# A change to a kernel

A Trainium2 kernel in raw Bass. Each change is traced through the code before it is run; then its result is given, and at the end why.

## The inputs

From the reference program:

~~~python
D_MODEL = 2048
BATCH = 1
SEQ = 256
DEPTH = 1
PLE_DIM = 256
A_HEADS = 16
A_KV_GROUPS = 4
A_REP = A_HEADS // A_KV_GROUPS
HEAD_DIM = 64
A_WIDTH = A_HEADS * HEAD_DIM
A_KV_WIDTH = A_KV_GROUPS * HEAD_DIM
CMP_LEN = 32
CMP_STRIDE = 16
CMP_RATIO = CMP_LEN // CMP_STRIDE
SEL_BLOCK = 64
SEL_TOP_N = 16
WINDOW = 512
Q_BLOCK = 128
FORCE_BONUS = 1000.0
B_WIDTH = D_MODEL // 2
B_GROUPS = 8
B_GROUP_DIM = B_WIDTH // B_GROUPS
B_CHUNK = 128
N_BRANCHES = 2
NEG = -1e30
EPS = 1e-6
IN_SPLITS = [A_WIDTH,
             6 * A_KV_WIDTH,
             3 * A_HEADS,
             A_WIDTH,
             2 * B_WIDTH,
             B_WIDTH,
             N_BRANCHES * D_MODEL]
IN_WIDTH = int(sum(IN_SPLITS))
SPLIT_IDX = [int(c) for c in np.cumsum(IN_SPLITS)[:-1]]
DEPTH_2 = 2
N_META = 16
GRID_W = 64
EPS_2 = 1e-5
N_EVEN = (DEPTH_2 + 1) // 2
N_ODD = DEPTH_2 // 2
SSD_HEAD_DIM = 64
SSD_WIDTH = D_MODEL
SSD_HEADS = SSD_WIDTH // SSD_HEAD_DIM
SSD_GROUPS = 8
SSD_STATE = 128
def setup_inputs(seed=0):
    out = dict(first_inputs(seed))
    for name, value in second_inputs(seed + 1).items():
        if name != "x":
            out[name + "_2"] = value
    return out
def setup_inputs(seed=0):
    import zlib
    import numpy as np
    out = dict(_drawn_inputs(seed))
    spreads = {}
    factors = {'cmp_pe_k': 8.0,
     'cmp_w1_k': 3.673,
     'cmp_w2_k': 3.627,
     'cmp_pe_v': 5.703,
     'ln_v_g': 7.526,
     'ln_v_b': 8.0,
     'sgu_b': 4.974,
     'e_norm_g_2': 3.155,
     'e_conv_b_2': 3.18,
     'e_ssd_norm_g_2': 4.87,
     'e_dw_b_2': 7.323,
     'e_ln_g_2': 8.0,
     'e_ln_b_2': 8.0,
     'o_norm_g_2': 8.0,
     'o_rpb_2': 8.0,
     'final_norm_g_2': 22.166,
     'e_D_2': 37.911}
    for name, (base, spread) in spreads.items():
        noise = np.random.default_rng([zlib.crc32(name.encode()), seed]).standard_normal(out[name].shape)
        drawn = base * np.exp(spread * noise) if base else spread * noise
        out[name] = __import__('jax').numpy.asarray(drawn.astype(out[name].dtype))
    for name, factor in factors.items():
        out[name] = (out[name] * factor).astype(out[name].dtype)
    return out
~~~

## The kernel

This version passes the check below. Parts that the changes do not touch are left out, as marked.

~~~python
from contextlib import ExitStack
import concourse.bass as bass
from concourse import mybir
F = mybir.dt.float32
R = mybir.dt.float32r
ALU = mybir.AluOpType
ACT = mybir.ActivationFunctionType
AX = mybir.AxisListType
ds = bass.ds
P = 128
D = 2048
DT = D // P
S1 = 256
META = 16
T2 = S1 + META
HD = 64
NEG = -1e30
UNITS = 32
HEADS, GROUPS = 16, 4
CMP_LEN, CMP_STRIDE = 32, 16
NC = S1 // CMP_STRIDE - 1
AW = HEADS * HD
PLE = 256
BW = 1024
BG = 8
EPS1 = 1e-6
SH, SG, SN = 32, 8, 128
K5, K31 = 5, 31
EPS2 = 1e-5
GRID = 64
KH, KWIN = 4, 16
C_GATE = AW + 6 * GROUPS * HD
C_ZA = C_GATE + 3 * HEADS
C_UV = C_ZA + AW
C_ZB = C_UV + 2 * BW
C_MERGE = C_ZB + BW
E_Z, E_XS, E_BC, E_DT = 0, D, 2 * D, 3 * D
E_ZB = E_DT + 2 * SH
E_GV = E_ZB + D
E_GG = E_GV + D
(R_NORM, R_FINAL, R_ENORM, R_SSD, R_ONORM, R_FNORM, R_LNG, R_LNB, R_DWB, R_LNV) = range(10)
R_DW = 10
R_CW = R_DW + K31
R_CB = R_CW + 2 * K5
R_META = R_CB + 2
NROW = R_META + META
CH = 2048
RING = 4
SEED = 3
_STREAMS = [("kvc", 1, 4, 2), ("qa", 1, 4, 2), ("qb", 1, 4, 2), ("kvs", 1, 4, 2), ("gate", 0, 1, 1), ("kvw", 1, 4, 2), ("zuz", 8, 32, 16),
            ("merge", 8, 32, 16), ("upa", 2, 8, 8), ("upb", 2, 8, 8), ("ple", 0, 2, 8),
            ("out1", 4, 16, 8), ("pgate", 4, 16, 8),
            ("gv", 4, 16, 8), ("dt", 0, 1, 1), ("gg", 4, 16, 8), ("xs", 4, 16, 8), ("bc", 4, 16, 8),
            ("zb2", 4, 16, 8), ("z2", 4, 16, 8), ("oa", 4, 16, 8), ("ob", 4, 16, 8),
            ("v", 4, 16, 8), ("k", 4, 16, 8), ("q", 4, 16, 8), ("z3", 4, 16, 8), ("o3", 4, 16, 8)]
class Stream:
    def __init__(self, name, its, chunks, pairs, c0, p0):
        self.name, self.its, self.chunks, self.pairs, self.c0, self.p0 = name, its, chunks, pairs, c0, p0
        self.end = c0 + chunks
        self.ppi = pairs // its if its else pairs
ST = {}
_c = _p = 0
for _n, _i, _k, _q in _STREAMS:
    ST[_n] = Stream(_n, _i, _k, _q, _c, _p)
    _c += _k
    _p += _q
CHUNKS = _c
STREAM_OF = [n for n, _, k, _ in _STREAMS for _j in range(k)]
NATURAL = {"gate": 48, "dt": 64}
KIND = [n if n in NATURAL or n == "ple" else "" for n in STREAM_OF]
_SPLITS = [("h1", 4), ("oa1", 4), ("ob1", 4), ("p", 1), ("merged", 4), ("x1", 4), ("h2", 4), ("ya", 4),
           ("yb", 4), ("h3", 4), ("o3", 4)]
SPL = {}
_g = 0
for _n, _k in _SPLITS:
    SPL[_n] = (_g, _k)
    _g += _k
LO_ENGINE = ("dve", "pool")
LO = []
_done = {"dve": 0, "pool": 0}
for _n in STREAM_OF:
    for _h in range(2):
        _who = LO_ENGINE[_h]
        _done[_who] += 1
        LO.append((_who, _done[_who]))
SSD_COLS = [(0, 0, 0, T2, 0), (0, 1, P, T2, 272), (1, 0, 0, P, 416), (1, 1, 0, 2 * P, 544),
            (0, 2, 2 * P, T2, 800), (1, 2, 0, T2, 816)]
TMPC = {"gg": 0, "z2": 8}
class Steps:
    def __init__(self, eng, sem):
        self.eng, self.sem, self.n = eng, sem, 0
    def do(self, ins):
        ins.then_inc(self.sem, 1)
        self.n += 1
    def sync(self, back=0):
        self.eng.wait_ge(self.sem, self.n - back)
def build(nc, A, out):
    with ExitStack() as ctx:
        def sb(name, shape, dt=F):
            return ctx.enter_context(nc.sbuf_tensor(name, shape, dt))
        sems = {}
        def S(name):
            if name not in sems:
                sems[name] = ctx.enter_context(nc.semaphore(name))
            return sems[name]
        raw = [sb(f"raw{i}", [P, CH]) for i in range(RING)]
        whi = [sb(f"whi{i}", [P, CH], R) for i in range(2)]
        wlo = [sb(f"wlo{i}", [P, CH], R) for i in range(2)]
        MH = sb("op_hi", [P, DT, T2], R)
        ML = sb("op_lo", [P, DT, T2], R)
        RES = sb("residual", [P, DT, T2])
        PC = sb("param_cols", [P, DT, NROW])
# ... lines 113 to 123 left out
        AN = 20352
        arena = sb("arena", [P, AN])
        ps = ctx.enter_context(nc.psum_tensor("ps", [P, 8, 512], F))
        def ar(off, *dims):
            n = 1
            for d in dims:
                n *= d
            assert off + n <= AN, (off, dims)
            v = arena[:, off:off + n]
            if len(dims) == 1:
                return v
            names = "abcd"[:len(dims)]
            kw = {names[i]: dims[i] for i in range(len(dims))}
            return v.rearrange(f"p ({' '.join(names)}) -> p {' '.join(names)}", **kw)
        SQX = ar(16724, 2, 4, T2)
        xnat = ar(0, 2, D)
        PR = ar(11392, D)
        qkvT = ar(0, 20, S1)
        Vn = ar(5120, 2, 2, S1)
        KX = ar(6144, 4, S1)
# ... lines 144 to 146 left out
        DM = ar(19860, 384)
        ON = ar(11392, 2, AW)
# ... lines 149 to 151 left out
        KB = ar(18900, 2, NC, CMP_LEN)
        VCB = ar(14400, 2, 512)
        Pc = ar(15424, 2, HEADS, NC)
        PcT = ar(15904, 2, 2, P)
        BC = ar(16416, 2, HEADS, NC)
        MC = ar(16896, 2, HEADS, NC)
        KCD = ar(17376, GROUPS, NC)
        VCN = ar(17440, S1)
# ... lines 160 to 166 left out
        ZA = ar(13440, 8, S1)
        UV = ar(15488, 16, S1)
        Vv = ar(17536, 8, S1)
        ZB = ar(7168, 8, S1)
        SQv = ar(9216, 8, S1)
        VN = ar(9216, 2, 8, P)
        SGB = ar(6144, 8, P)
        WS = ar(0, 8, P)
        WST = ar(1024, 8, P)
        SGB2 = ar(19584, 2, S1)
        GA = ar(2048, 16, S1)
        GB = ar(9216, 16, S1)
# ... lines 179 to 182 left out
        PH, PL = MH[:, 0:2, 0:S1], ML[:, 0:2, 0:S1]
        GU = ar(0, DT, T2)
        XBC = ar(4352, 32, T2)
        XS = ar(4352, DT, T2)
        ZB2 = ar(8704, DT, T2)
        q = 13056
        ROWS = ar(q, 2, 2, 2, T2)
        TRI = ar(q, 2, 3, T2)
        q += 2176
        SEG = ar(q, 2, 1088)
        q += 2176
        CBM = ar(q, 1088)
        q += 1088
        XST = ar(q, 2, T2)
        BS = ar(q + 2 * T2, T2)
        q += 3 * T2
        XNAT = ar(q, 3, S1)
        assert q + 768 <= AN
        CSUM = sb("conv_sum", [P, T2])
        dtN = sb("dt_nat", [P, 3, 2 * SH])
        cN = sb("cum_nat", [P, 3, 2 * SH])
        sp = [ar(15240 + 192 * i, 3, 2 * SH) for i in range(6)]
        aN = ar(15240 + 192 * 6, 3, 2 * SH)
        alog = ar(15240 + 192 * 7, 2 * SH)
        dtb = ar(15240 + 192 * 7 + 64, 2 * SH)
        CF = ar(13056 + 4352, 2, T2)
        TMP = ar(16724, 2, 2, T2)
        CS = ar(20080, T2)
        ACC = ar(16180, 2, T2)
        KT = ar(0, DT, T2)
        VO = ar(4352, 3, D)
        QO = ar(10496, DT, S1)
        q = 14592
        BIAS = ar(q, 2, 2, T2)
        SO = ar(q + 4 * T2, 2, 2, T2)
        q += 8 * T2
        PT1 = ar(q, 2, S1)
        PT2 = ar(q + 512, S1)
        QS = ar(q + 768, 2, S1)
        KS = ar(q + 1280, 2, T2)
        MW = ar(q + 1824, GRID)
        TAB = ar(14592, 7, P)
        onat = ar(0, 2, D)
        XF = ar(4352, DT, S1)
        tab_dram = nc.dram_tensor("rpb_table", [SH, 7, P], F, kind="Internal").ap()
        bias_dram = nc.dram_tensor("bias_by_column", [SH, GRID, 7, GRID], F, kind="Internal").ap()
        cum_dram = nc.dram_tensor("cum_rows", [2 * SH, T2], F, kind="Internal").ap()
        W_in = A["w_in"][0].rearrange("(t p) n -> p t n", p=P)
        W_ein = A["e_w_in_2"][0].rearrange("(t p) n -> p t n", p=P)
        W_eout = A["e_w_out_2"][0].rearrange("(t p) n -> p t n", p=P)
        W_oin = A["o_w_in_2"][0].rearrange("(t p) n -> p t n", p=P)
        W_oout = A["o_w_out_2"][0].rearrange("(t p) n -> p t n", p=P)
        W_up = {k: A[f"w_up_{k}"][0].rearrange("(t p) n -> p t n", p=P) for k in "ab"}
# ... lines 236 to 238 left out
        SRC = {"kvc": (W_in, AW, 0), "qa": (W_in, 0, 0), "qb": (W_in, AW // 2, 0),
               "kvs": (W_in, AW + 512, 0), "kvw": (W_in, AW + 1024, 0), "zuz": (W_in, C_ZA, 0),
               "merge": (W_in, C_MERGE, 0), "upa": (W_up["a"], 0, 0), "upb": (W_up["b"], 0, 0),
               "out1": (W_out, 0, 0), "pgate": (W_pg, 0, 0), "gv": (W_ein, E_GV, 0),
               "gg": (W_ein, E_GG, 0), "xs": (W_ein, E_XS, 0), "bc": (W_ein, E_BC, 0),
               "z2": (W_ein, E_Z, 0), "zb2": (W_ein, E_ZB, 0), "oa": (W_eout, 0, 0),
               "ob": (W_eout, 0, DT), "v": (W_oin, 2 * D, 0), "k": (W_oin, D, 0), "q": (W_oin, 0, 0),
               "z3": (W_oin, 3 * D, 0), "o3": (W_oout, 0, 0)}
# ... lines 247 to 250 left out
        hi_ready, half_done = S("hi_ready"), S("half_done")
        lo_sem = {"dve": S("lo_dve"), "pool": S("lo_pool")}
        acc_free = S("acc_free")
        src_ready, mh_ready, ml_ready = S("src_ready"), S("mh_ready"), S("ml_ready")
        def half_view(buf, c, n):
            name = STREAM_OF[c]
            if name in NATURAL:
                w = 8 * NATURAL[name]
                return buf[:, n * w:(n + 1) * w]
            if name == "ple":
                return buf[:, :].rearrange("p (t n) -> p t n", t=2)[:, :, 512 * n:512 * n + 512]
            return buf[:, :].rearrange("p (t n) -> p t n", t=8)[:, :, P * n:P * n + P]
        def lo_wait(eng, c, n):
            who, count = LO[2 * c + n]
            eng.wait_ge(lo_sem[who], count)
        def raw_free(eng, c):
            for who in ("dve", "pool"):
                counts = [LO[2 * c + n][1] for n in range(2) if LO[2 * c + n][0] == who]
                if counts:
                    eng.wait_ge(lo_sem[who], max(counts))
        def load_chunk(sp_eng, s, i, dst, src):
            c = s.c0 + i
            if c >= RING:
                raw_free(sp_eng, c - RING)
            sp_eng.dma_start(dst, src).then_inc(landed[c % RING], 16)
        def load_stream(sp_eng, name, between=None):
            s = ST[name]
            w, col, row = SRC[name]
            per = s.chunks // s.pairs
            for i in range(s.chunks):
                r = row + 8 * (i % per)
                at = col + 256 * (i // per)
                load_chunk(sp_eng, s, i, wide[(s.c0 + i) % RING], w[:, r:r + 8, at:at + 256])
                if between is not None:
                    between(i)
        def split_hi(act, c, n):
            if c >= CHUNKS:
                return
            if n == 0:
                act.wait_ge(landed[c % RING], 16 * (c // RING + 1))
            if c >= 2:
                same = KIND[c] == KIND[c - 2]
                act.wait_ge(half_done, 2 * c + n - 3 if same else 2 * c - 2)
            nc.scalar.activation(half_view(whi[c % 2], c, n), half_view(raw[c % RING], c, n), ACT.Copy).then_inc(hi_ready, 1)
        def split_lo(eng, kind, c, n):
            if c >= CHUNKS or LO[2 * c + n][0] != kind:
                return
            own = nc.vector if kind == "dve" else nc.gpsimd
            eng.wait_ge(hi_ready, 2 * c + n + 1)
            own.tensor_tensor(half_view(wlo[c % 2], c, n), half_view(raw[c % RING], c, n), half_view(whi[c % 2], c, n).bitcast(F),
                              ALU.subtract).then_inc(lo_sem[kind], 1)
        def halves(eng, kind, c):
            for n in range(2):
                if kind == "act":
                    split_hi(eng, c, n)
                else:
                    split_lo(eng, kind, c, n)
        def pair_wait(eng, s, j):
            eng.wait_ge(half_done, 2 * (s.c0 + (j + 1) * s.chunks // s.pairs))
        def stream_side(eng, kind, name, evac=None, extra=None):
            s = ST[name]
            per = s.chunks // s.pairs
            for i in range(s.chunks):
                halves(eng, kind, s.c0 + i + 2)
                if (i + 1) % per == 0 and evac is not None:
                    j = i // per
                    pair_wait(eng, s, j)
                    evac(j, (s.p0 + j) % 2)
                if extra is not None:
                    extra(i)
        def multiply(pe, s, i, n, NT, off=0, tile0=0, need=None):
            cpp = s.chunks // s.pairs
            c = s.c0 + i
            j = i // cpp
            b = 2 * ((s.p0 + j) % 2)
            if n == 0 and i % cpp == 0 and s.p0 + j >= 2:
                pe.wait_ge(acc_free, s.p0 + j - 1)
            lo_wait(pe, c, n)
            for k in range(8):
                t = tile0 + 8 * (i % cpp) + k
                if need is not None and n == 0 and j == 0:
                    g0, groups = SPL[need]
                    per = 8 * cpp // groups
                    if (t - tile0) % per == 0:
                        pe.wait_ge(ml_ready, g0 + (t - tile0) // per + 1)
                wh = hi8[c % 2][:, k, n * P:(n + 1) * P]
                wl = lo8[c % 2][:, k, n * P:(n + 1) * P]
                xh, xl = MH[:, t, off:off + NT], ML[:, t, off:off + NT]
                o = ps[:, b + n, 0:NT]
                nc.tensor.matmul(o, wh, xh, start=(i % cpp == 0 and k == 0), stop=False)
                nc.tensor.matmul(o, wh, xl, start=False, stop=False)
                mm = nc.tensor.matmul(o, wl, xh, start=False, stop=(i % cpp == cpp - 1 and k == 7))
            mm.then_inc(half_done, 1)
        def stream_pe(pe, name, NT=S1, off=0, tile0=0, need=None, lo=0, hi=None):
            s = ST[name]
            for i in range(lo, s.chunks if hi is None else hi):
                for n in range(2):
                    multiply(pe, s, i, n, NT, off, tile0, need)
# ... lines 349 to 364 left out
        def pairof(par):
            return slice(2 * par, 2 * par + 2)
        def split_op_act(act, name, src, hi, per, free_at=0, only=None):
            g0, n = SPL[name]
            if free_at:
                act.wait_ge(half_done, 2 * free_at)
            for g in range(n) if only is None else [only]:
                act.wait_ge(src_ready, g0 + g + 1)
                nc.scalar.activation(hi(g), src(g), ACT.Copy).then_inc(mh_ready, 1)
        def split_op_dve(dve, name, src, hi, lo, g):
            g0, n = SPL[name]
            dve.wait_ge(mh_ready, g0 + g + 1)
            nc.vector.tensor_tensor(lo(g), src(g), hi(g).bitcast(F), ALU.subtract).then_inc(ml_ready, 1)
        def op(t, NT, n=4, tile0=0, off=0):
            return lambda g: t[:, tile0 + n * g:tile0 + n * (g + 1), off:off + NT]
        norm_sq, norm_sqfree = S("norm_sq"), S("norm_sqfree")
        norm_half, norm_ms, norm_rt = S("norm_half"), S("norm_ms"), S("norm_rt")
        NORM = {n: i for i, n in enumerate(["h1", "fin1", "h2", "ya", "cf", "h3", "fin2"])}
        def norm_act(act, name, src, NT, by_group=None):
            e = NORM[name]
            for g in range(4):
                if by_group is not None:
                    act.wait_ge(by_group, g + 1)
                if e or g >= 2:
                    act.wait_ge(norm_sqfree, 4 * e + g - 1)
                nc.scalar.activation(SQX[:, g % 2, :, 0:NT], src(g), ACT.Square).then_inc(norm_sq, 1)
            act.wait_ge(norm_ms, e + 1)
            nc.scalar.activation(rstd[:, 0:NT], ms[:, 0:NT], ACT.Sqrt).then_inc(norm_rt, 1)
        def norm_pe(pe, name, NT, bank=4):
            e = NORM[name]
            for g in range(4):
                pe.wait_ge(norm_half, 4 * e + g + 1)
                for t in range(2):
                    mm = nc.tensor.matmul(ps[:, bank, 0:NT], ones[:, :], SQX[:, g % 2, t, 0:NT],
                                          start=(g == 0 and t == 0), stop=(g == 3 and t == 1))
                mm.then_inc(norm_sqfree, 1)
        def norm_dve(dve, v, name, NT, eps, bank=4, width=D):
            e = NORM[name]
            for g in range(4):
                dve.wait_ge(norm_sq, 4 * e + g + 1)
                nc.vector.tensor_tensor(SQX[:, g % 2, 0:2, 0:NT], SQX[:, g % 2, 0:2, 0:NT], SQX[:, g % 2, 2:4, 0:NT],
                                        ALU.add).then_inc(norm_half, 1)
            dve.wait_ge(norm_sqfree, 4 * e + 4)
            nc.vector.tensor_scalar(ms[:, 0:NT], ps[:, bank, 0:NT], 1.0 / width, eps, ALU.mult,
                                    ALU.add).then_inc(norm_ms, 1)
            dve.wait_ge(norm_rt, e + 1)
            v.do(nc.vector.reciprocal(rstd[:, 0:NT], rstd[:, 0:NT]))
            v.sync()
# ... lines 413 to 466 left out
            def load_rows(G):
                for hp in range(2):
                    sp_eng.wait_ge(S("rows_used"), G * 4 + (2 * hp - 2 + SEED))
                    src = bass.AP(cum_dram.tensor, G * (4 * T2) + hp * 2 * T2,
                                  [[0, P], [SH * T2, 2], [T2, 2], [1, T2]])
                    nc.sync.dma_start(ROWS[:, hp], src).then_inc(S(f"rows_landed_{hp}"), 16)
# ... lines 473 to 475 left out
            def load_bias(G):
                for e in range(2):
                    sp_eng.wait_ge(S("bias_used"), G * 2 + (e - 1 + SEED))
                    for qt in range(2):
                        for r in range(2):
                            row = KH - 1 - 2 * qt - r
                            src = bias_dram[ds(G * 2 + e, 1), :, row:row + KH, :].rearrange("a q j c -> (a q) (j c)")
                            dst = BIAS[GRID * r:GRID * (r + 1), e, qt, META:T2]
                            nc.sync.dma_start(dst, src).then_inc(S(f"bias_landed_{e}"), 16)
# ... lines 485 to 492 left out
        @block.gpsimd
        def _(pool):
            g = Steps(pool, S("pool_step"))
            def side(name):
                stream_side(pool, "pool", name)
            def one(name, chunks=1):
                for i in range(chunks):
                    halves(pool, "pool", ST[name].c0 + i + 2)
            def diag(t, cmp, step):
                nc.gpsimd.affine_select(out=t[:, :], in_=ones[:, :], compare_op=cmp, fill=0.0, base=0,
                                        pattern=[[step, P]], channel_multiplier=-step).then_inc(S("consts_ready"), 1)
# ... lines 504 to 513 left out
            def zero_w1(j):
                g.do(nc.gpsimd.memset(W1[j], 0.0))
                g.do(nc.gpsimd.memset(W2[j], 0.0))
                g.sync()
                pool.sem_inc(S("w1_zeroed"), 1)
            zero_w1(0)
            halves(pool, "pool", 0)
            halves(pool, "pool", 1)
            pool.wait_ge(S("pc_ready"), 4)
            zero_w1(1)
            side("kvc")
            side("qa")
            pool.wait_ge(ml_ready, sum(SPL["h1"]))
            dci = dc_i.bitcast(mybir.dt.int32).rearrange("p (a n) -> p a n", a=2)
            g.do(nc.gpsimd.iota(dci, pattern=[[P, 2], [-CMP_STRIDE, NC]], base=-(CMP_LEN - 1), channel_multiplier=1))
# ... lines 529 to 562 left out
            for n in ("gg", "xs", "bc", "zb2", "z2", "oa", "ob", "v"):
                side(n)
            pool.wait_ge(S("bias_stored"), 7 * 16)
            pool.wait_ge(ml_ready, sum(SPL["h3"]))
            g.do(nc.gpsimd.memset(BIAS, 0.0))
            g.do(nc.gpsimd.memset(MW, 0.0))
# ... lines 569 to 580 left out
            def add_mask(G):
                for e in range(2):
                    pool.wait_ge(S(f"bias_landed_{e}"), G * 64 + 64)
                    for qt in range(2):
                        b = BIAS[:, e, qt, META:T2].rearrange("p (j c) -> p j c", j=KH)
                        ins = nc.gpsimd.tensor_tensor(b, b, MW.unsqueeze(1).to_broadcast([P, KH, GRID]), ALU.add)
                    ins.then_inc(S("bias_ready"), 1)
# ... lines 588 to 595 left out
        def _(act):
            a = Steps(act, S("act_step"))
            def side(name, evac=None, **kw):
                stream_side(act, "act", name, evac, **kw)
            def one(name, chunks=1):
                for i in range(chunks):
                    halves(act, "act", ST[name].c0 + i + 2)
            def tiles(dst, j):
                return dst[:, 2 * j:2 * j + 2, :]
            def copy_to(dst, fn, NT, scale=1.0):
                def evac(j, par):
                    nc.scalar.activation(tiles(dst, j), ps[:, pairof(par), 0:NT], fn,
                                         scale=scale).then_inc(acc_free, 1)
                return evac
            def via_tmp(fn, name, NT):
                def evac(j, par):
                    if TMPC[name] + j >= 2:
                        act.wait_ge(S("tmp_used"), TMPC[name] + j - 1)
                    nc.scalar.activation(TMP[:, par, :, 0:NT], ps[:, pairof(par), 0:NT], fn).then_inc(acc_free, 1)
                return evac
# ... lines 616 to 620 left out
            def load_w1(j):
                act.wait_ge(S("w1_zeroed"), j + 1)
                nm = "kv"[j]
                for half in range(2):
                    o = slice(HD * half, HD * (half + 1))
                    nc.scalar.dma_start(W1[j][o, :, HD * half:HD * (half + 1)],
                                        A[f"cmp_w1_{nm}"][0].rearrange("l d e -> d l e")).then_inc(S(f"w1_landed_{nm}"), 16)
                    nc.scalar.dma_start(W2[j][o, HD * half:HD * (half + 1)], A[f"cmp_w2_{nm}"][0]).then_inc(S(f"w1_landed_{nm}"), 16)
                    nc.scalar.dma_start(peT[o, j, :], A[f"cmp_pe_{nm}"][0].rearrange("l d -> d l"),
                                        allow_slow_non_contiguous=True).then_inc(S(f"w1_landed_{nm}"), 16)
            def silu_hidden(j):
                act.wait_ge(S("hid_summed"), j + 1)
                if j:
                    act.wait_ge(S("kc_psum"), 1)
                nc.scalar.activation(hid, ps[:, 4, 0:2 * NC].rearrange("p (a n) -> p a n", a=2),
                                     ACT.Silu).then_inc(S("hid_ready"), 1)
# ... lines 637 to 659 left out
            def kvw_extra(i):
                if i == 2:
                    act.wait_ge(S("pct_psum"), 1)
                    nc.scalar.activation(PcT[0:120], ps[0:120, 6, :].rearrange("p (a b n) -> p a b n", a=2, b=2),
                                         ACT.Copy).then_inc(S("pct_ready"), 1)
# ... lines 665 to 670 left out
            def zuz_to(j):
                t = 2 * j
                dst = ZA[:, t:t + 2] if t < 8 else UV[:, t - 8:t - 6] if t < 24 else ZB[:, t - 24:t - 22]
                pair_wait(act, zu, j)
                nc.scalar.activation(dst, ps[:, pairof((zu.p0 + j) % 2), 0:S1], ACT.Copy).then_inc(acc_free, 1)
            def attn_exp(U):
                b = U % 2
                act.wait_ge(S("a_negmax"), U + 1)
                if U >= 2:
                    act.wait_ge(S("a_ptpsum"), U - 1)
                nc.scalar.activation(Eb[:, b, 0:P], SCb[:, b, 0:P], ACT.Exp, bias=small[:, 2 * b:2 * b + 1],
                                     accum_out=small[:, 8 + 2 * b:9 + 2 * b])
                nc.scalar.activation(Eb[:, b, P:384], SCb[:, b, P:384], ACT.Exp, bias=small[:, 2 * b + 1:2 * b + 2],
                                     accum_out=small[:, 9 + 2 * b:10 + 2 * b]).then_inc(S("a_exp"), 1)
# ... lines 685 to 752 left out
            def pgate(j, par):
                nc.scalar.activation(tiles(G2, j), ps[:, pairof(par), 0:S1], ACT.Sigmoid).then_inc(acc_free, 1)
# ... lines 755 to 771 left out
            side("xs")
            act.wait_ge(acc_free, ST["bc"].p0)
            def silu_xs(j, par):
                x = XS[:, 2 * j:2 * j + 2, :]
                nc.scalar.activation(x, x, ACT.Silu).then_inc(S("xbc_ready"), 1)
            side("bc", silu_xs)
            act.wait_ge(acc_free, ST["zb2"].p0)
            for half in range(2):
                bc = XBC[:, 16 + 8 * half:24 + 8 * half, :]
                nc.scalar.activation(bc, bc, ACT.Silu).then_inc(S("xbc_ready"), 1)
            act.wait_ge(S("xbc_ready"), 10)
            s = ST["zb2"]
            def zb2_to(G):
                def evac(par):
                    dst = ZB2.rearrange("p (h i) n -> p i h n", h=2)[:, ds(G + 0, 1)].rearrange("p a h n -> p (a h) n")
                    nc.scalar.activation(dst, ps[:, pairof(par), 0:T2], ACT.Copy).then_inc(acc_free, 1)
                return evac
            for it in range(SG // 2):
                for gg in range(2):
                    G = 2 * it + gg
# ... lines 792 to 824 left out
            norm_act(act, "cf", op(GU, T2), T2, S("cf_centred"))
            act.wait_ge(half_done, 2 * ST["oa"].end)
            for gq in range(5):
                if gq < 4:
# ... lines 829 to 850 left out
                    def soft_exp(e, n):
                        act.wait_ge(S("n_negmax"), n)
                        for qt in range(2):
                            ins = nc.scalar.activation(SO[:, e, qt, :], SO[:, e, qt, :], ACT.Exp, bias=small[:, 16 + 2 * e + qt:17 + 2 * e + qt],
                                                       accum_out=small[:, 20 + 2 * e + qt:21 + 2 * e + qt])
                        ins.then_inc(S("n_exp"), 1)
                    def pair_done(h):
                        if h % 4 == 3:
                            j = 2 * it + h // 4
                            pair_wait(act, s, j)
                            z3_to(j, (s.p0 + j) % 2)
                        halves(act, "act", s.c0 + 4 * it + h // 2 + 2)
# ... lines 863 to 879 left out
        def _(dve):
            v = Steps(dve, S("dve_step"))
            V = nc.vector
            def side(name, evac=None, **kw):
                stream_side(dve, "dve", name, evac, **kw)
            def one(name, chunks=1):
                for i in range(chunks):
                    halves(dve, "dve", ST[name].c0 + i + 2)
            def tl(j, base=0):
                return slice(base + 2 * j, base + 2 * j + 2)
# ... lines 890 to 903 left out
            dve.wait_ge(S("pc_ready"), 4)
            V.tensor_copy(RES[:, :, 0:META], PC[:, :, R_META:NROW]).then_inc(S("meta_ready"), 1)
            norm_dve(dve, v, "h1", S1, EPS1)
            apply_dve(dve, v, "h1", op(RES, S1, off=META), R_NORM, S1)
            def blocks(j):
                dve.wait_ge(S(f"w1_landed_{'kv'[j]}"), 96)
                if j:
                    dve.wait_ge(S("hid_summed"), 1)
                for half in range(2):
                    src = qkvT[:, 8 + 2 * j + half, :]
                    win = bass.AP(src.tensor, src.offset, [src.ap[0], [CMP_STRIDE, NC], [1, CMP_LEN]])
                    ins = V.tensor_tensor(KB[:, half], win, peT[:, j:j + 1, :].to_broadcast([P, NC, CMP_LEN]), ALU.add)
                ins.then_inc(S("kb_ready"), 1)
# ... lines 917 to 936 left out
                def heads_of(t):
                    return t.rearrange("p a (h e) n -> p a h e n", e=2)[:, :, :, e, :]
# ... lines 939 to 945 left out
            def swap_halves(br, t):
                src = qkvT[:, 12 + 4 * br + t, :]
                V.tensor_copy(KX[0:HD, 2 * br + t, :], src[HD:P])
                V.tensor_copy(KX[HD:P, 2 * br + t, :], src[0:HD]).then_inc(S("kx_ready"), 1)
# ... lines 950 to 973 left out
            def attn_soft(U):
                b, h = U % 2, 4 * (U // 8) + U % 8 // 2
                dve.wait_ge(S("a_scores"), U + 1)
                if U >= 2:
                    dve.wait_ge(S("a_exp"), U - 1)
                V.scalar_tensor_tensor(out=SCb[:, b, :], in0=DM, scalar=nslopes[:, h:h + 1], in1=ps[:, 4 + b, 0:384],
                                       op0=ALU.mult, op1=ALU.add).then_inc(S("a_biased"), 1)
                dve.wait_ge(S("a_biased"), U + 1)
                V.tensor_reduce(small[:, 2 * b:2 * b + 1], SCb[:, b, 0:P], AX.X, ALU.max, negate=True)
                V.tensor_reduce(small[:, 2 * b + 1:2 * b + 2], SCb[:, b, P:384], AX.X, ALU.max, negate=True).then_inc(S("a_negmax"), 1)
# ... lines 984 to 1009 left out
            for m in range(mg.chunks):
# ... lines 1011 to 1021 left out
                if m == 4:
                    dve.wait_ge(S("v_var"), 1)
                    V.tensor_scalar(ms[:, 0:S1], ps[:, 5, 0:S1], 1.0 / BW, EPS1, ALU.mult, ALU.add).then_inc(S("v_ms"), 1)
                if m == 5:
                    dve.wait_ge(S("v_rt"), 1)
# ... lines 1027 to 1038 left out
                if m == 8:
                    v.sync()
                    for t in range(8):
                        V.tensor_scalar(Vv[:, t, :], Vv[:, t, :], PC[:, 8 + t, R_LNV:R_LNV + 1], None, ALU.add).then_inc(S("v_normed"), 1)
                if m in (11, 12):
                    dve.wait_ge(S("sgb_landed"), 16)
# ... lines 1045 to 1065 left out
            def up_a(j, par):
                g_ = GA[:, tl(j), :]
                V.tensor_tensor(g_, g_, ps[:, pairof(par), 0:S1], ALU.mult).then_inc(acc_free, 1)
            def up_b(j, par):
                gb = GB[:, tl(j), :]
                ga = GA[:, tl(j), :]
                V.tensor_tensor(gb, gb, ps[:, pairof(par), 0:S1], ALU.mult).then_inc(acc_free, 1)
                dve.wait_ge(acc_free, ST["upb"].p0 + j + 1)
                v.do(V.tensor_tensor(ga, ga, gb, ALU.add))
# ... lines 1075 to 1085 left out
            def add_res(NT, off=0, name=None):
                def evac(j, par):
                    r = RES[:, tl(j), off:off + NT]
                    ins = V.tensor_tensor(r, r, ps[:, pairof(par), 0:NT], ALU.add).then_inc(acc_free, 1)
                return evac
            side("out1", add_res(S1, META))
# ... lines 1092 to 1095 left out
            def ple_add(j, par):
                t = tl(j)
                dve.wait_ge(acc_free, ST["pgate"].p0 + j + 1)
                v.do(V.tensor_tensor(PLEb[:, t, :], PLEb[:, t, :], G2[:, t, :], ALU.mult))
                v.sync()
                v.do(V.tensor_tensor(RES[:, t, META:T2], RES[:, t, META:T2], PLEb[:, t, :], ALU.add))
            side("pgate", ple_add)
            v.sync()
            dve.sem_inc(S("x2_ready"), 1)
            norm_dve(dve, v, "fin1", S1, EPS1)
            for t in range(DT):
                ins = V.scalar_tensor_tensor(out=RES[:, t, META:T2], in0=RES[:, t, META:T2], scalar=PC[:, t, R_FINAL:R_FINAL + 1],
                                             in1=rstd[:, 0:S1], op0=ALU.mult, op1=ALU.mult)
                if t % 4 == 3:
# ... lines 1110 to 1114 left out
            def times(dst, name, NT, per=2, base=0):
                s = ST[name]
                def evac(j, par):
                    dve.wait_ge(acc_free, s.p0 + j + 1)
                    d = dst[:, tl(j), 0:NT]
                    V.tensor_tensor(d, d, TMP[:, par, :, 0:NT], ALU.mult).then_inc(S("tmp_used"), 1)
                return evac
# ... lines 1122 to 1128 left out
            v.do(V.tensor_tensor(sp[0][:, 0:2, :], ps[:, b, 0:128].rearrange("p (a n) -> p a n", a=2),
                                 dtb.unsqueeze(1).to_broadcast([P, 2, 2 * SH]), ALU.add))
            v.do(V.tensor_tensor(sp[0][0:META, 2, :], ps[0:META, b, 128:192], dtb[0:META], ALU.add))
            v.sync()
            dve.sem_inc(acc_free, 1)
            dve.sem_inc(S("dtr_ready"), 1)
            for i in range(3):
                for d, tri in enumerate((triF, triB)):
# ... lines 1137 to 1142 left out
            dve.wait_ge(S("sp_exp"), 2)
            v.do(V.tensor_scalar(sp[2], sp[1], 2.0, None, ALU.add))
            v.sync()
            v.do(V.reciprocal(sp[2], sp[2]))
# ... lines 1147 to 1152 left out
            for k in range(8, 0, -1):
                v.sync()
                v.do(V.scalar_tensor_tensor(out=sp[4], in0=sp[4], scalar=1.0 / (2 * k + 1), in1=sp[3], op0=ALU.add, op1=ALU.mult))
            v.sync()
            v.do(V.scalar_tensor_tensor(out=sp[4], in0=sp[4], scalar=1.0, in1=sp[2], op0=ALU.add, op1=ALU.mult))
            v.do(V.tensor_scalar(sp[5], sp[0], 0.0, None, ALU.max))
            v.sync()
            v.do(V.scalar_tensor_tensor(out=dtN[:, :, :], in0=sp[4], scalar=2.0, in1=sp[5], op0=ALU.mult, op1=ALU.add))
            v.sync()
            v.do(V.scalar_tensor_tensor(out=aN, in0=dtN[:, :, :], scalar=-1.0, in1=alog.unsqueeze(1).to_broadcast([P, 3, 2 * SH]),
                                        op0=ALU.mult, op1=ALU.mult))
            v.sync()
            dve.sem_inc(S("a_nat_ready"), 1)
            side("gg", times(GU, "gg", T2))
            dve.wait_ge(S("tmp_used"), TMPC["gg"] + 8)
            for d in range(2):
                dve.wait_ge(S("cum_psum"), d + 1)
                V.tensor_copy(CF[0:SH, d, :], ps[0:SH, 4 + d, 0:T2]).then_inc(S("cum_rows_ready"), 1)
            def conv5(name, half):
                def evac(j, par):
                    def col(k, c):
                        return PC[:, 2 * j + k, c:c + 1]
                    x = [ps[:, 2 * par + k, 0:T2] for k in range(2)]
                    o = [XBC[:, 16 * half + 2 * j + k, :] for k in range(2)]
                    for k in range(2):
                        v.do(V.tensor_scalar(o[k], x[k], col(k, R_CW + 4 + half), col(k, R_CB + half), ALU.mult, ALU.add))
                    for tap in (0, 1, 3, 4):
                        d = tap - 2
                        lo, hi = max(0, -d), T2 - max(0, d)
                        for k in range(2):
                            last = tap == 4 and k == 1
                            v.sync(0 if last else 1)
                            ins = V.scalar_tensor_tensor(out=o[k][:, lo:hi], in0=x[k][:, lo + d:hi + d], scalar=col(k, R_CW + 2 * tap + half),
                                                         in1=o[k][:, lo:hi], op0=ALU.mult, op1=ALU.add)
                            if last:
                                ins.then_inc(acc_free, 1)
                            else:
                                v.do(ins)
                return evac
            def conv31(tile, part):
                x = GU[:, tile, :]
                mid = K31 // 2
                def w(tap):
                    return PC[:, tile, R_DW + tap:R_DW + tap + 1]
                if part == 0:
                    v.sync()
                    v.do(V.memset(ACC[:, 1, T2 - 1:T2], 0.0))
                    v.do(V.tensor_scalar(ACC[:, 0, :], x, w(mid), PC[:, tile, R_DWB:R_DWB + 1],
                                         ALU.mult, ALU.add))
                    v.do(V.tensor_scalar(ACC[:, 1, 0:T2 - 1], x[:, 1:T2], w(mid + 1), None, ALU.mult))
                taps = [k for k in range(K31) if k not in (mid, mid + 1)]
                cuts = (0, 6, 14, 22, 29)
                for n in range(cuts[part], cuts[part + 1]):
                    d = taps[n] - mid
                    lo, hi = max(0, -d), T2 - max(0, d)
                    v.sync(1)
                    v.do(V.scalar_tensor_tensor(out=ACC[:, n % 2, lo:hi], in0=x[:, lo + d:hi + d], scalar=w(taps[n]), in1=ACC[:, n % 2, lo:hi],
                                                op0=ALU.mult, op1=ALU.add))
                if part == 3:
                    v.sync()
                    v.do(V.tensor_tensor(x, ACC[:, 0, :], ACC[:, 1, :], ALU.add))
                    v.sync()
                    v.do(V.tensor_tensor(CSUM[:, :], CSUM[:, :], x, ALU.add))
            def conv_tile(base):
                return lambda i: conv31(base + i // 4, i % 4)
            v.do(V.memset(CSUM[:, :], 0.0))
            side("xs", conv5("xs", 0), extra=conv_tile(0))
            dve.wait_ge(S("cn_psum"), 1)
            v.do(V.tensor_copy(cN[:, 0:2, :], ps[:, 6, 0:128].rearrange("p (a n) -> p a n", a=2)))
            v.do(V.tensor_copy(cN[0:META, 2, :], ps[0:META, 6, 128:192]))
            v.sync()
            dve.sem_inc(S("tri_free"), 1)
            side("bc", conv5("bc", 1), extra=conv_tile(4))
            dve.wait_ge(acc_free, ST["zb2"].p0)
            v.sync()
            dve.wait_ge(S("d_landed"), 32)
            def seg(G, h):
                b, hp = h % 2, h // 2
                dve.wait_ge(S(f"rows_landed_{hp}"), G * 16 + 16)
                dve.wait_ge(S("y_psum"), G * 4 + (h - 1 + SEED))
                for i, (d, st, lo, hi, at) in enumerate(SSD_COLS):
                    n = P if st < 2 else META
                    ins = V.tensor_scalar(SEG[0:n, b, at:at + hi - lo], ROWS[0:n, hp, d, h % 2, lo:hi],
                                          cN[0:n, st, ds(G * 4 + (SH * d + h), 1)], 0.0, ALU.subtract, ALU.min)
                ins.then_inc(S("seg_ready"), 1)
            def weigh(G, h, cols=SSD_COLS):
                b = h % 2
                if cols[0] == SSD_COLS[0]:
                    dve.wait_ge(S("seg_exp"), G * 4 + (h + 1))
                    dve.sem_inc(S("rows_used"), 1)
                for i, (d, st, lo, hi, at) in enumerate(cols):
                    n = P if st < 2 else META
                    sg = SEG[0:n, b, at:at + hi - lo]
                    ins = V.scalar_tensor_tensor(out=sg, in0=sg, scalar=dtN[0:n, st, ds(G * 4 + (SH * d + h), 1)],
                                                 in1=CBM[0:n, at:at + hi - lo], op0=ALU.mult, op1=ALU.mult)
                if cols[-1] == SSD_COLS[-1]:
                    ins.then_inc(S("w_ready"), 1)
            def y_tile(G, k):
                dve.wait_ge(S("y_psum"), G * 4 + (2 * k + 2 + SEED))
                t = ds(G * 2 + k, 1)
                xt = XS[:, t, :].rearrange("p a n -> p (a n)")
                V.scalar_tensor_tensor(out=xt, in0=xt, scalar=Dcol[:, t], in1=ps[:, 4 + k, 0:T2],
                                       op0=ALU.mult, op1=ALU.add).then_inc(S("y_used"), 1)
            dve.wait_ge(S("xbc_ready"), 10)
            for it in range(SG // 2):
                for gg in range(2):
                    G = 2 * it + gg
                    seg(G, 0)
                    seg(G, 1)
                    def masked_cb(cols):
                        for d, st, lo, hi, at in cols:
                            n = P if st < 2 else META
                            dlo, dn = P * st, n
                            src = ps[0:n, (6, 7, 5)[st], :]
                            m = (triF, triB)[d]
                            if hi - lo > dn:
                                rest = (lo + dn, hi) if d == 0 else (lo, dlo)
                                V.tensor_copy(CBM[0:n, at + rest[0] - lo:at + rest[1] - lo], src[:, rest[0]:rest[1]])
                            v.do(V.tensor_tensor(CBM[0:n, at + dlo - lo:at + dlo - lo + dn], src[:, dlo:dlo + dn], m[0:n, 0:dn], ALU.mult))
                        v.sync()
                    dve.wait_ge(S("cb_psum"), G * 2 + 1)
# ... lines 1274 to 1291 left out
            apply_dve(dve, v, "ya", op(XS, T2), R_SSD, T2, dst=op(XS, T2))
            side("oa", add_res(T2), extra=conv_tile(12))
            dve.wait_ge(S("zb2_silu"), 1)
            v.sync()
            dve.sem_inc(S("conv31_done"), 1)
            dve.wait_ge(S("cf_sum"), 1)
            v.do(V.tensor_scalar(ms[:, :], ps[:, 5, 0:T2], 1.0 / D, None, ALU.mult))
# ... lines 1299 to 1303 left out
            for gq in range(6):
                if gq < 4:
                    for t in range(4 * gq, 4 * gq + 4):
                        ins = V.scalar_tensor_tensor(out=GU[:, t, :], in0=GU[:, t, :], scalar=PC[:, t, R_LNG:R_LNG + 1], in1=rstd[:, :],
                                                     op0=ALU.mult, op1=ALU.mult)
                    ins.then_inc(S("cf_scaled"), 1)
# ... lines 1310 to 1323 left out
            def stage(it, h):
                half, e, G, H = slice(HD * (h % 2), HD * (h % 2) + HD), h % 2, 4 * it + h // 2, 8 * it + h
                dve.wait_ge(S("n_scores"), H + (SEED - 1))
                V.tensor_scalar(QS[0:HD, e, :], QO[half, ds(G + 0, 1), :].rearrange("p a n -> p (a n)"), 1.0, None, ALU.mult)
                V.tensor_scalar(KS[0:HD, e, :], KT[half, ds(G + 0, 1), :].rearrange("p a n -> p (a n)"), 1.0, None, ALU.mult) \
                    .then_inc(S("n_staged"), 1)
            def soft(it, h):
                e, H = h % 2, 8 * it + h
                dve.wait_ge(S("n_scores"), H + (1 + SEED))
                dve.wait_ge(S("bias_ready"), H + 1)
                dve.wait_ge(S("n_ptpsum"), H + (SEED - 1))
                V.tensor_tensor(SO[:, e], BIAS[:, e], ps[:, 4:6, 0:T2], ALU.add).then_inc(S("bias_used"), 1)
                dve.wait_ge(S("bias_used"), H + (1 + SEED))
                V.tensor_reduce(small[:, 16 + 2 * e:18 + 2 * e], SO[:, e], AX.X, ALU.max, negate=True).then_inc(S("n_negmax"), 1)
            def acc(it, h):
                e, H, G = h % 2, 8 * it + h, 4 * it + h // 2
                dve.wait_ge(S("n_exp"), H + 1)
# ... lines 1341 to 1382 left out
        def _(pe):
            T = nc.tensor
# ... lines 1385 to 1403 left out
            def hidden(j):
                pe.wait_ge(S("kb_ready"), j + 1)
                for l in range(CMP_LEN):
                    mm = T.matmul(ps[:, 4, 0:2 * NC].rearrange("p (a n) -> p a n", a=2), W1[j][:, l, :], KB[:, :, :, l],
                                  start=(l == 0), stop=(l == CMP_LEN - 1))
                mm.then_inc(S("hid_summed"), 1)
# ... lines 1410 to 1549 left out
            for i in range(2):
# ... lines 1551 to 1553 left out
                for j in range(4):
# ... lines 1555 to 1566 left out
                    if j % 2 == 1:
                        pe.wait_ge(S("ple_psum"), pr + 1)
                        pe.sem_inc(half_done, 1)
            stream_pe(pe, "out1", need="merged")
            stream_pe(pe, "pgate", need="x1")
            norm_pe(pe, "fin1", S1)
            norm_pe(pe, "h2", T2)
            stream_pe(pe, "gv", NT=T2, need="h2")
            natural(pe, "dt", [(0, P), (P, P), (2 * P, META)], 2 * SH)
            stream_pe(pe, "gg", NT=T2)
            pe.wait_ge(S("a_nat_ready"), 1)
            for d in range(2):
                for i in range(3):
                    n = P if i < 2 else META
                    mm = T.matmul(ps[0:SH, 4 + d, 0:T2], aN[0:n, i, SH * d:SH * d + SH], TRI[0:n, d, i, :], start=(i == 0), stop=(i == 2))
                mm.then_inc(S("cum_psum"), 1)
            stream_pe(pe, "xs", NT=T2)
            pe.wait_ge(S("cum_rows_ready"), 2)
            for d in range(2):
                for i in range(3):
                    n = P if i < 2 else META
                    mm = T.transpose(ps[0:n, 6, 64 * i + SH * d:64 * i + SH * d + SH], CF[0:SH, d, P * i:P * i + n], ident[0:SH, 0:SH])
            mm.then_inc(S("cn_psum"), 1)
            stream_pe(pe, "bc", NT=T2)
            s = ST["zb2"]
            for it in range(SG // 2):
                for gg in range(2):
                    G = 2 * it + gg
                    multiply(pe, s, 2 * G, 0, T2)
                    pe.wait_ge(S("staged"), G + 1)
                    def cb(i):
                        n = P if i < 2 else META
                        return T.matmul(ps[0:n, (6, 7, 5)[i], 0:T2], BS[:, P * i:P * i + n], CS, start=True, stop=True)
                    cb(0)
                    cb(1).then_inc(S("cb_psum"), 1)
                    pe.wait_ge(S("y_used"), G * 2 + SEED)
                    for i in range(3):
                        n = P if i < 2 else META
                        for k in range(2):
                            o = ps[0:n, 4, 256 * i + P * k:256 * i + P * k + P] if i < 2 else ps[0:n, 5, P * k:P * k + P]
                            mm = T.transpose(o, XST[:, k, P * i:P * i + n], ident[:, :])
                    mm.then_inc(S("x_psum"), 1)
                    pe.wait_ge(S("xnat_ready"), G + 1)
                    cb(2).then_inc(S("cb_psum"), 1)
                    for h in range(4):
                        for i in {0: (1,), 2: (2, 3)}.get(h, ()):
                            multiply(pe, s, 2 * G + i // 2, i % 2, T2)
                        pe.wait_ge(S("w_ready"), G * 4 + (h + 1))
                        o = HD * (h % 2)
                        for i, (d, st, lo, hi, at) in enumerate(SSD_COLS):
                            n = P if st < 2 else META
                            mm = T.matmul(ps[o:o + HD, 4 + h // 2, lo:hi], XNAT[0:n, st, HD * h:HD * h + HD], SEG[0:n, h % 2, at:at + hi - lo],
                                          start=(i == 0), stop=(i == len(SSD_COLS) - 1))
                        mm.then_inc(S("y_psum"), 1)
            stream_pe(pe, "z2", NT=T2)
            norm_pe(pe, "ya", T2)
            stream_pe(pe, "oa", NT=T2, need="ya")
            pe.wait_ge(S("conv31_done"), 1)
            mm = T.matmul(ps[:, 5, 0:T2], ones[:, :], CSUM[:, :], start=True, stop=True)
# ... lines 1626 to 1643 left out
            def n_scores(it, h):
                e, H = h % 2, 8 * it + h
                pe.wait_ge(S("n_staged"), H + 1)
                pe.wait_ge(S("bias_used"), H + SEED)
                for qt in range(2):
                    mm = T.matmul(ps[:, 4 + qt, 0:T2], QS[0:HD, e, P * qt:P * qt + P], KS[0:HD, e, :], start=True, stop=True)
                mm.then_inc(S("n_scores"), 1)
            def n_transposes(it, h):
                e, H = h % 2, 8 * it + h
                pe.wait_ge(S("n_exp"), H + 1)
                pe.wait_ge(S("n_pt"), H + SEED)
                pe.wait_ge(S("n_acc"), H + SEED)
                for qt in range(2):
                    for kt in range(3):
                        n = P if kt < 2 else META
                        o = ps[0:n, 6, S1 * kt + P * qt:S1 * kt + P * qt + P] if kt < 2 else ps[0:n, 7, P * qt:P * qt + P]
                        mm = T.transpose(o, SO[:, e, qt, P * kt:P * kt + n], ident[:, :])
                mm.then_inc(S("n_ptpsum"), 1)
            def n_sums(it, h):
                e, H, G = h % 2, 8 * it + h, 4 * it + h // 2
                pe.wait_ge(S("n_pt"), H + (1 + SEED))
                for qt in range(2):
                    for kt in range(3):
                        n = P if kt < 2 else META
                        w = PT1[:, kt, P * qt:P * qt + P] if kt < 2 else PT2[0:META, P * qt:P * qt + P]
                        at = S1 + 128 * e + HD * qt
                        mm = T.matmul(ps[:, 7, at:at + HD], w, VO[0:n, kt, ds(G * P + HD * e, HD)],
                                      start=(kt == 0), stop=(kt == 2))
                mm.then_inc(S("n_pv"), 1)
# ... lines 1673 to 1697 left out
_INS = ["x", "p", "norm_g", "w_in", "cmp_pe_k", "cmp_w1_k", "cmp_w2_k", "cmp_pe_v", "cmp_w1_v", "cmp_w2_v", "ln_v_g",
# ... lines 1699 to 1702 left out
def kernel(**inputs):
# ... lines 1704 to 1708 left out
    for name in _INS:
        a = np.ascontiguousarray(inputs[name])
        arrays[f"in_{name}_dram"] = a
        aps[name] = nc.dram_tensor(f"in_{name}_dram", a.shape, mybir.dt.from_np(a.dtype), kind="ExternalInput").ap()
    out = nc.dram_tensor("out_0_dram", (1, S1, D), F, kind="ExternalOutput").ap()
# ... lines 1714 to 1717 left out
~~~

## The check

Each version is built for the chip and then run in the instruction-level simulator with its race detector on. The run must end, and the outputs must be finite and agree with the reference within bounds. A version can fail by a data race, a semaphore race, a deadlock, NaN or inf, wrong values, a read of memory that it has not written, or a refusal by the build. The simulator fills memory that was never written with NaN and refuses most reads of bytes that still belong to an earlier tile.

## Change 1, to the kernel above

~~~diff
--- before.py
+++ after.py
@@ -75,12 +75,12 @@
 for _n, _k in _SPLITS:
     SPL[_n] = (_g, _k)
     _g += _k
-LO_ENGINE = ("dve", "pool")
+LO_ENGINE = {"xs": "pool", "bc": "pool", "oa": "pool"}
 LO = []
 _done = {"dve": 0, "pool": 0}
 for _n in STREAM_OF:
     for _h in range(2):
-        _who = LO_ENGINE[_h]
+        _who = LO_ENGINE.get(_n, "dve")
         _done[_who] += 1
         LO.append((_who, _done[_who]))
 SSD_COLS = [(0, 0, 0, T2, 0), (0, 1, P, T2, 272), (1, 0, 0, P, 416), (1, 1, 0, 2 * P, 544),
@@ -208,7 +208,6 @@
         CF = ar(13056 + 4352, 2, T2)
         TMP = ar(16724, 2, 2, T2)
         CS = ar(20080, T2)
-        ACC = ar(16180, 2, T2)
         KT = ar(0, DT, T2)
         VO = ar(4352, 3, D)
         QO = ar(10496, DT, S1)
@@ -1191,26 +1190,27 @@
                 return evac
             def conv31(tile, part):
                 x = GU[:, tile, :]
+                acc = [ps[:, 5, 0:T2], ps[:, 7, 0:T2]]
                 mid = K31 // 2
                 def w(tap):
                     return PC[:, tile, R_DW + tap:R_DW + tap + 1]
                 if part == 0:
                     v.sync()
-                    v.do(V.memset(ACC[:, 1, T2 - 1:T2], 0.0))
-                    v.do(V.tensor_scalar(ACC[:, 0, :], x, w(mid), PC[:, tile, R_DWB:R_DWB + 1],
+                    v.do(V.memset(acc[1][:, T2 - 1:T2], 0.0))
+                    v.do(V.tensor_scalar(acc[0], x, w(mid), PC[:, tile, R_DWB:R_DWB + 1],
                                          ALU.mult, ALU.add))
-                    v.do(V.tensor_scalar(ACC[:, 1, 0:T2 - 1], x[:, 1:T2], w(mid + 1), None, ALU.mult))
+                    v.do(V.tensor_scalar(acc[1][:, 0:T2 - 1], x[:, 1:T2], w(mid + 1), None, ALU.mult))
                 taps = [k for k in range(K31) if k not in (mid, mid + 1)]
                 cuts = (0, 6, 14, 22, 29)
                 for n in range(cuts[part], cuts[part + 1]):
                     d = taps[n] - mid
                     lo, hi = max(0, -d), T2 - max(0, d)
                     v.sync(1)
-                    v.do(V.scalar_tensor_tensor(out=ACC[:, n % 2, lo:hi], in0=x[:, lo + d:hi + d], scalar=w(taps[n]), in1=ACC[:, n % 2, lo:hi],
+                    v.do(V.scalar_tensor_tensor(out=acc[n % 2][:, lo:hi], in0=x[:, lo + d:hi + d], scalar=w(taps[n]), in1=acc[n % 2][:, lo:hi],
                                                 op0=ALU.mult, op1=ALU.add))
                 if part == 3:
                     v.sync()
-                    v.do(V.tensor_tensor(x, ACC[:, 0, :], ACC[:, 1, :], ALU.add))
+                    v.do(V.tensor_tensor(x, acc[0], acc[1], ALU.add))
                     v.sync()
                     v.do(V.tensor_tensor(CSUM[:, :], CSUM[:, :], x, ALU.add))
             def conv_tile(base):
@@ -1223,6 +1223,8 @@
             v.sync()
             dve.sem_inc(S("tri_free"), 1)
             side("bc", conv5("bc", 1), extra=conv_tile(4))
+            v.sync()
+            dve.sem_inc(S("conv_banks_free"), 1)
             dve.wait_ge(acc_free, ST["zb2"].p0)
             v.sync()
             dve.wait_ge(S("d_landed"), 32)
@@ -1594,6 +1596,8 @@
                     G = 2 * it + gg
                     multiply(pe, s, 2 * G, 0, T2)
                     pe.wait_ge(S("staged"), G + 1)
+                    if G == 0:
+                        pe.wait_ge(S("conv_banks_free"), 1)
                     def cb(i):
                         n = P if i < 2 else META
                         return T.matmul(ps[0:n, (6, 7, 5)[i], 0:T2], BS[:, P * i:P * i + n], CS, start=True, stop=True)
~~~

### Trace

1. The hunks, in order.
 - `LO_ENGINE`/`_who`: the owner of each low half changes from "by half index" to "by stream". `xs`, `bc` and `oa` go to Pool and every other stream goes to DVE. Touches `LO`, `lo_dve`, `lo_pool`, `wlo`.
 - `ACC = ar(16180, 2, T2)` is deleted.
 - `conv31`: `acc = [ps[:, 5, 0:T2], ps[:, 7, 0:T2]]` replaces `ACC`. Touches PSUM banks 5 and 7, in a memset, two `tensor_scalar`, 29 `scalar_tensor_tensor` and the closing `tensor_tensor`.
 - After `side("bc", ...)`: `v.sync()` and an increment of the new semaphore `conv_banks_free`.
 - PE `zb2` loop: at `G == 0`, a wait for `conv_banks_free` >= 1 before `cb(0)`.

2. Are the low-half counts still consistent? `kvc` has 4 chunks, so `LO[0..7]` is now ("dve",1) to ("dve",8), where before it was dve 1, pool 1, dve 2, and so on. `split_lo` returns on `LO[2 * c + n][0] != kind`, and otherwise increments `lo_sem[kind]` once. Each count is assigned in stream order, the order in which each engine's `halves` calls run. `multiply` uses `lo_wait(pe, c, n)`, which looks up the same table. `raw_free` takes the maximum count per owner: for a DVE-only chunk it finds counts for `dve` and none for `pool`, and `if counts` skips the latter. For chunk 0 it waits `lo_dve` >= 2. The table agrees with itself.

3. Who owns the chunks at a stream's edge? During `gg`, i=14 and i=15 call `halves` for c0+16 and c0+17, which are `xs` chunks 0 and 1. DVE skips them and Pool's `side(n)` over ("gg","xs",...) takes them. During `bc`, i=14 and i=15 reach `zb2` 0 and 1. Pool skips, and DVE's `side("bc", ...)` takes both halves. The last `oa` chunks reach `ob`, again DVE. Every half printed has one owner.

4. Can `wlo[c % 2]` be overwritten early now that writers alternate between engines? The writer waits `hi_ready` >= 2c+n+1. ACT raised that only after `half_done` >= 2c+n-3, or 2c-2 on a change of kind. Half (c-2, n) has index 2(c-2)+n, so its completion count is 2c+n-3. PE has therefore finished reading the old low half, and had waited for its writer. The chain writer, PE, ACT, new writer orders it.

5. Does DVE's second half create a cycle in the `zb2` loop? For chunk 2G+2, n=1, DVE needs `hi_ready`, which needs PE's `multiply(pe, s, 2 * G, 1, T2)`, issued at `h == 0` after `xnat_ready` and `cb(2)`. The position of DVE's corresponding `halves` calls falls in a left-out part after `cb_psum`. The printed lines do not decide it. The printed region before the loop has no such cycle: `side("bc", ...)` needs only `bc` halves from PE.

6. Is bank 5 free when the convolution starts in `xs`? Its last previous use is the `cum_psum` matmul with d=1 into `ps[0:SH, 4 + d, 0:T2]`. DVE waits `cum_psum` >= 2 and then copies bank 5 to `CF`. `conv31(0, 0)` is later on the same DVE queue and begins with `v.sync()`, which waits for the `CSUM` memset issued after that copy, and halves and evacuations lie between. While `xs` and `bc` run, PE accumulates in banks 0 to 3, and the `cn` transposes go to bank 6. The printed lines show no other engine in banks 5 or 7 there.

7. Does PE enter banks 5 and 7 too soon afterwards? At G=0, `multiply(pe, s, 2 * G, 0, T2)` uses banks 0 to 3. Then comes `pe.wait_ge(S("conv_banks_free"), 1)`, then `cb(0)` into bank 6, `cb(1)` into bank 7, and the transposes into 4 and 5. DVE increments only after `v.sync()`, so `conv31(7, 3)` has completed. That increment does not wait for any `zb2` work by PE, so this pair closes without a cycle.

8. What of tiles 8 to 15? The old `ACC` spanned 16180 to 16724, inside `SEG` (15232 to 17408), so tiles 8 to 11 could not run while `SEG` was live. Their call is not printed. In `oa`, `extra=conv_tile(12)` uses banks 5 and 7 while PE uses 0 to 3. The `ya` norm uses bank 4 and precedes `oa`. PE writes bank 5 for the `CSUM` total only after `pe.wait_ge(S("conv31_done"), 1)`, which DVE raises after `v.sync()`. This closes.

9. Is the accumulation itself ordered and legal? Part 0 issues the memset of `acc[1][:, 271:272]`, then `acc[0]`, then `acc[1][:, 0:271]`. For n=0, `v.sync(1)` leaves only the `acc[1]` write outstanding, and n=0 reads `acc[0]`. For n=1 it leaves n=0 outstanding and reads `acc[1]`. A middle trip, n=14 (part 2, after `v.do` calls of an evacuation), has still more behind it. For n=28, only n=27 on the other bank is outstanding. All these writes are fp32, and 272 columns are 1088 bytes, inside a 2048-byte bank. Each `scalar_tensor_tensor` has `in0` = `x` in SBUF and `in1` in PSUM, with the weight as a `[P, 1]` pointer scalar. That is one PSUM tensor input.

10. The closing instruction of a tile is `v.do(V.tensor_tensor(x, acc[0], acc[1], ALU.add))`. Its first input is `ps[:, 5, 0:T2]` and its second is `ps[:, 7, 0:T2]`. Both are tensor inputs and both are in PSUM. Is this permitted? The Trainium skill (PSUM) says a VectorE instruction may take at most one tensor input from PSUM, and that with two the chip reads the second as zeros without an error. The exceptions are pointer scalars and the `MATCH_VALUE_LOAD` pairs, and a plain add is neither. The former line read two SBUF slices of `ACC`, so this breach is new.

11. What does it do? It is traced unconditionally at part 3 for all 16 tiles, first at i=3 of `xs`. If the instruction is checked against the operand rule, the kernel is refused before it runs. If it ran as the chip does, `x` would keep only `acc[0]`: the centre tap, the bias and the 15 taps with even n. Taps mid+1 and the 14 with odd n would vanish, and `CSUM` and `GU` would be wrong. The Trainium skill does not say which build stage tests this rule.

12. Weighing. Counts, buffer reuse and bank handover close on the printed lines. The possible cycle in step 5 rests on left-out lines. The illegal operand pair is certain on every schedule and is met at construction if the build enforces the operand rule. Forecast: the build refuses the two-PSUM-input `tensor_tensor`; failing that, the values come out wrong.

Verdict before the run: the build refuses it (chance of passing: 17 in 100).

### Result

The version was refused by the build.

~~~text
AssertionError: tensor_tensor: in0 and in1 cannot both be in PSUM; an instruction reads at most one non-scalar input from PSUM (copy one to SBUF first)
  line 883, in side: stream_side(dve, "dve", name, evac, **kw)
  line 319, in stream_side: extra(i)
  line 1217, in <lambda>: return lambda i: conv31(base + i // 4, i % 4)
  line 1213, in conv31: v.do(V.tensor_tensor(x, acc[0], acc[1], ALU.add))
~~~

## Trying a fix

Step 10 found it: the message's `in0` and `in1` are `acc[0]` (bank 5) and `acc[1]` (bank 7), met at line 1213. A repair needs one sum in SBUF first. Tile `x` serves, since every tap has finished reading it. No other printed `conv31` line pairs two PSUM tensors.

~~~diff
--- before.py
+++ after.py
@@ -1211,5 +1211,7 @@
                 if part == 3:
                     v.sync()
-                    v.do(V.tensor_tensor(x, acc[0], acc[1], ALU.add))
+                    v.do(V.tensor_copy(x, acc[0]))
+                    v.sync()
+                    v.do(V.tensor_tensor(x, x, acc[1], ALU.add))
                     v.sync()
                     v.do(V.tensor_tensor(CSUM[:, :], CSUM[:, :], x, ALU.add))
~~~

The existing `v.sync()` finishes all taps before `x` is overwritten, and the new one orders the copy before the add, which then has one PSUM input. The sum keeps its value and no buffer is added. The extra step is counted by `v.do`. The remaining risk is a fault hidden by the refusal: DVE now makes both low halves inside loops whose `halves` calls are left out, so a cycle is possible there. A pass is more likely. Chance of passing: 73 in 100.

The patched version passed the check.

The pass confirms that the closing add was the fault and that no left-out loop deadlocks with DVE making both low halves; the patched version was not run on a chip. The patch cures the fault for the check, since the copy and the add now read one tensor each from PSUM, and the accumulators stay in banks 5 and 7. It adds one VectorE instruction and one `v.sync()` per tile. The forecast's doubt about the loops was a guess at left-out lines.

## Why change 1 failed

A VectorE instruction may read at most one tensor input from PSUM, which the Trainium skill's PSUM page states and the builder asserts. In the kernel before the change, both inputs of the closing add were slices of the SBUF `arena`, so the same line was legal. The tap instructions stay legal after the move, because each pairs one PSUM tensor with `x` in SBUF.

On a chip. The build refuses this version, so no program exists and nothing reaches a chip.

The trace in hindsight. Step 10 decided it, by the real cause. Step 6 is false in "halves and evacuations lie between": before `conv31(0, 0)`, at i=0 of `xs`, DVE's `halves` concern `xs` chunk 2, which is Pool's, and the first evacuation comes at i=1. Between the copy to `CF` and `conv31(0, 0)`, the printed lines show only the memset of `CSUM`. Step 9 is false in "after `v.do` calls of an evacuation": evacuations precede parts 1 and 3 (n=6 and n=22), and n=14 follows n=13 with no evacuation between. Neither alters the forecast. The result settles that the build enforces the operand rule, left open in step 11. The cycle of step 5 rested on left-out lines. The "all 16 tiles" of step 11 rests partly on a left-out call for tiles 8 to 11.

To carry over. When an accumulator pair moves from SBUF to PSUM, check each VectorE instruction that takes both as tensor inputs, the final combining add above all, since it may read at most one tensor from PSUM.
